# A change to a kernel

A Trainium2 kernel in raw Bass. Each change is traced through the code before it is run; then its result is given, and at the end why.

## The inputs

From the reference program:

~~~python
D_MODEL = 2048
BATCH = 1
SEQ = 256
DEPTH = 1
CTX_LEN = 256
GRID_W = 64
ATTN_HEADS = 8
ATTN_HEAD_DIM = 64
ATTN_VALUE_DIM = 2 * ATTN_HEAD_DIM
ATTN_WIDTH = ATTN_HEADS * ATTN_VALUE_DIM
QK_WIDTH = 2 * ATTN_HEADS * ATTN_HEAD_DIM
ROPE_THETA = 10000.0
Q_BLOCK = 128
POOL_WINDOWS = (2, 4, 8, 16)
POOL_GROUPS = len(POOL_WINDOWS)
POOL_WIDTH = D_MODEL // 2
POOL_GROUP_DIM = POOL_WIDTH // POOL_GROUPS
N_BRANCHES = 2
D_FF = 4 * D_MODEL
EPS = 1e-6
Q_OFF = 0
K_OFF = Q_OFF + QK_WIDTH
V_OFF = K_OFF + QK_WIDTH
P_OFF = V_OFF + ATTN_WIDTH
G_OFF = P_OFF + POOL_WIDTH
IN_WIDTH = G_OFF + N_BRANCHES * D_MODEL
DEPTH_2 = 2
N_MIXERS = 3
HEAD_DIM = 64
ROPE_DIM = HEAD_DIM // 4
ROPE_THETA_2 = 500000.0
NORM_EPS = 1e-5
A_HEADS = D_MODEL // HEAD_DIM
A_KV_HEADS = A_HEADS // 8
A_GROUP = A_HEADS // A_KV_HEADS
A_WIDTH = A_HEADS * HEAD_DIM
A_KV_WIDTH = A_KV_HEADS * HEAD_DIM
A_IN = 2 * A_WIDTH + 2 * A_KV_WIDTH
A_WINDOW = 128
A_QBLOCK = 128
B_HEADS = D_MODEL // HEAD_DIM
def setup_inputs(seed=0):
    out = dict(first_inputs(seed))
    for name, value in second_inputs(seed + 1).items():
        if name != "x":
            out[name + "_2"] = value
    return out
def setup_inputs(seed=0):
    import zlib
    import numpy as np
    out = dict(_drawn_inputs(seed))
    spreads = {}
    factors = {'q_norm_w': 4.414,
     'k_norm_w': 3.638,
     'lambda_q1': 8.0,
     'lambda_q2': 3.935,
     'norm_w_2': 8.0,
     'final_norm_w_2': 2.784,
     'a_sinks_2': 8.0,
     'b_cmp_k_pos_2': 8.0,
     'b_cmp_k_w1_2': 3.632,
     'b_cmp_k_w2_2': 3.637,
     'b_cmp_v_pos_2': 6.603}
    for name, (base, spread) in spreads.items():
        noise = np.random.default_rng([zlib.crc32(name.encode()), seed]).standard_normal(out[name].shape)
        drawn = base * np.exp(spread * noise) if base else spread * noise
        out[name] = __import__('jax').numpy.asarray(drawn.astype(out[name].dtype))
    for name, factor in factors.items():
        out[name] = (out[name] * factor).astype(out[name].dtype)
    return out
~~~

## The kernel

This version passes the check below. Parts that the changes do not touch are left out, as marked.

~~~python
from contextlib import ExitStack
import concourse.bass as bass
import concourse.mybir as mybir
import numpy as np
F32, F32R, I32 = mybir.dt.float32, mybir.dt.float32r, mybir.dt.int32
ACT = mybir.ActivationFunctionType
ALU = mybir.AluOpType
AX = mybir.AxisListType
P = 128
D = 2048
KT = D // P
NW = 512
UK = 4
L = 256
# ... lines 15 to 19 left out
HD = 64
# ... lines 21 to 29 left out
UNIT, GROUP = {}, {}
UNITS = _g = 0
for _name, _nu, _ng in PHASES:
    UNIT[_name], GROUP[_name] = UNITS, _g
    UNITS, _g = UNITS + _nu, _g + _ng
FRONT = [("u", 0), ("u", 1), ("k", 0), ("k", 1), ("q", 0), ("q", 1), ("v", 0), ("v", 1)]
FRONT_COLS = {"q": 0, "k": W1, "v": 2 * W1, "u": 3 * W1}
# ... lines 37 to 57 stand in the diff
_b = 0
for _name, _nb in BUILDS:
    BUILD[_name] = _b
    _b += _nb
RMS = {"rows": 0, "att1": 1, "mlp": 25, "a": 27, "b": 28, "final": 29}
# ... lines 63 to 75 left out
def plus(base, step, i):
    return base if i is None else base + step * i
def dit_kernel(nc, a, out):
    ctx = ExitStack()
    sb = lambda n, s, d=F32: ctx.enter_context(nc.sbuf_tensor(n, s, d))
    sem = lambda n: ctx.enter_context(nc.semaphore(n))
    v3 = lambda ap, n: ap.rearrange("p (t n) -> p t n", n=n)
    raw = sb("raw", [P, 4, UK, NW])
# ... lines 84 to 89 left out
    qkv = sb("qkv", [P, 10240])
    with nc.sbuf_tensor("front", [P, 8192], F32), nc.sbuf_tensor("ghi", [P, KT, L], F32R) as ghi, \
# ... lines 92 to 97 left out
    res, rows, big = arena[:, 0:4096], arena[:, 4096:8192], arena[:, 8192:16384]
# ... lines 99 to 102 left out
    modcol = sb("modcol", [P, 64])
    scale_x, shift_x = sb("scale_x", [P, KT]), sb("shift_x", [P, KT])
    sel = sb("sel", [P, P + 2])
# ... lines 106 to 119 left out
    qkws = v3(big[:, 2688:2816], HD)
    rcos, rsin = v3(big[:, 2816:3200], HD), v3(big[:, 3200:3584], HD)
# ... lines 122 to 127 stand in the diff
    front_out = {("q", 0): qk6[:, 0:2], ("k", 0): qk6[:, 2:4], ("k", 1): qk6[:, 4:6], ("v", 0): v1[:, 0:2], ("v", 1): v1[:, 2:4],
                 ("u", 0): u_rows}
    gates = v3(big, 2 * D)
    dT = v3(res[:, 2048:4096], L)
    cflat = sb("cflat", [P, 2 * KT + 30])
    cvec = cflat[:, 0:2 * KT].rearrange("p (k c) -> p k c", c=2)
    band = rows[:, 2048:4096].rearrange("p (s g n) -> p s g n", s=2, g=4)
    poolw = big[:, 6144:8192].rearrange("p (g c n) -> p g c n", g=4, c=2)
    cosw, sinw = v3(tab[:, 0:384], HD), v3(tab[:, 384:768], HD)
    heads = v3(res[:, 0:2048], L)
    prob = v3(rows[:, 0:1024], NW)
    probT = rows[:, 1792:2304]
    slab2 = v3(rows[:, 0:768], P)
# ... lines 141 to 151 stand in the diff
    hid = v3(rows[:, 0:2048], W1)
    q2, z2 = v3(big[:, 0:4096], D), v3(big[:, 4096:8192], D)
# ... lines 154 to 156 left out
    norm, norm_q, norm_half = (silu_c[:, 0, 8 + T * n:8 + T * n + T] for n in range(3))
# ... lines 158 to 196 left out
    acc = ctx.enter_context(nc.psum_tensor("acc", [P, 4, NW], F32))
    turn = ctx.enter_context(nc.psum_tensor("turn", [P, 2, NW], F32))
    aux = ctx.enter_context(nc.psum_tensor("aux", [P, 2, NW], F32))
    aux_flat = aux[:, :, :].rearrange("p b n -> p (b n)")
    turn_flat = turn[:, :, :].rearrange("p b n -> p (b n)")
    raw_in = [sem(f"raw_in{i}") for i in range(4)]
    hi_ready, lo_ready = sem("hi_ready"), sem("lo_ready")
    units_used, cond_used, shared_done = sem("units_used"), sem("cond_used"), sem("shared_done")
    acc_freed = sem("acc_freed")
    turned = sem("turned")
    hi_rounded, xt_ready = sem("hi_rounded"), sem("xt_ready")
    act_chain, dve_chain = sem("act_chain"), sem("dve_chain")
    params_in, setup_turned, cols_ready = sem("params_in"), sem("setup_turned"), sem("cols_ready")
    silu_exp, modw_ready = sem("silu_exp"), sem("modw_ready")
    sumsq_ready, mean_ready, rstd_ready = sem("sumsq_ready"), sem("mean_ready"), sem("rstd_ready")
    normed = sem("normed")
    modcol_ready, modcol_taken = sem("modcol_ready"), sem("modcol_taken")
    modrow_ready, bias_in, c_in, rows_in = sem("modrow_ready"), sem("bias_in"), sem("c_in"), sem("rows_in")
    cond_ready, lam_done, sin_arg, sin_done = sem("cond_ready"), sem("lam_done"), sem("sin_arg"), sem("sin_done")
    lam_sum, half_set = sem("lam_sum"), sem("half_set")
    pool_in, pooled, pooled_copied = sem("pool_in"), sem("pooled"), sem("pooled_copied")
    slab_ready, slab_turned, slabT_ready = sem("slab_ready"), sem("slab_turned"), sem("slabT_ready")
# ... lines 219 to 225 stand in the diff
    x_in = [sem(f"x_in{n}") for n in range(4)]
    squared, res_done, norm_ready = (sem(n) for n in ("squared", "res_done", "norm_ready"))
    zeroed, q_roped, sinks_set = sem("zeroed"), sem("q_roped"), sem("sinks_set")
    gT_ready, gates_turned = sem("gT_ready"), sem("gates_turned")
    weighted, final_act, final_dve = sem("weighted"), sem("final_act"), sem("final_dve")
    masks_in, roped, dup_ready, norm_set = (sem(n) for n in ("masks_in", "roped", "dup_ready", "norm_set"))
    flat_turned, flat_copied, norm_turned, norm_copied = (sem(n) for n in (
        "flat_turned", "flat_copied", "norm_turned", "norm_copied"))
    scored, topped, sink_set, exped, weighed, summed, round_summed, taken, gate_tanh, o_ready, o_hi = (sem(n) for n in (
        "scored", "topped", "sink_set", "exped", "weighed", "summed", "round_summed", "taken", "gate_tanh", "o_ready", "o_hi"))
    probs_turned = sem("probs_turned0"), sem("probs_turned1")
    probsT_ready = sem("probsT_act"), sem("probsT_dve")
    cmp_scored, cmp_topped, cmp_exped, cmp_weighed, cmp_pT_ready, v_wide_ready = (sem(n) for n in (
        "cmp_scored", "cmp_topped", "cmp_exped", "cmp_weighed", "cmp_pT_ready", "v_wide_ready"))
    cmp_w_in, blk_ready, hid_ready = (sem(n) for n in ("cmp_w_in", "blk_ready", "hid_ready"))
    gelu_x, gelu_arg, gelu_tanh, gelu_done, hT_turned, hT_ready, cmp_out, cmp_stored = (sem(n) for n in (
        "gelu_x", "gelu_arg", "gelu_tanh", "gelu_done", "hT_turned", "hT_ready", "cmp_out", "cmp_stored"))
    gated, fin_in, out_sent = sem("gated"), sem("fin_in"), sem("out_sent")
    def front_destination(p):
        b, rows = FRONT_PRODUCTS[p % 12]
        name, j = FRONT[b]
        return front_out[name, rows][:, :, j * NW:(j + 1) * NW]
    def front_done(eng, p):
        (quarter, n) = divmod(p, 12)
        b, rows = FRONT_PRODUCTS[n]
        if FRONT[b][0] in "kv" and rows == 0:
            before = [c for c, r in FRONT_PRODUCTS[:n] if r == 0 and FRONT[c][0] in "kv"]
            eng.wait_ge(shared_done, 4 * quarter + len(before) + 1)
        else:
            eng.wait_ge(units_used, 2 * (8 * quarter + b) + 2)
    def chained(eng, signal):
        count = [0, 0]
        def link(ins, i=None):
            count[0] += 1
            ins.then_inc(signal, 1)
            eng.wait_ge(signal, plus(count[0], count[1], i))
        def looped(per, turns):
            count[1] = per
            start = count[0]
            def end():
                assert count[0] - start == per, (count[0] - start, per)
                count[0], count[1] = start + per * turns, 0
            return end
        return link, looped
# ... lines 270 to 276 stand in the diff
            count["load"], count[kind] = n + 1, count[kind] + 1
            if n >= 4:
# ... lines 279 to 305 stand in the diff
                    load_unit(w[k * 512:(k + 1) * 512, c0 + j * NW:c0 + (j + 1) * NW])
        def output_blocks(w):
            for n, k in OUT_ORDER:
                load_unit(w[k * 512:(k + 1) * 512, n * NW:(n + 1) * NW])
        for _ in range(CONDITIONS_FIRST):
            load_condition()
        for quarter in range(4):
            for name, j in FRONT:
                c0 = FRONT_COLS[name] + j * NW
# ... lines 315 to 342 left out
        for t, half, through, n in ((0, 0, final_act, 1), (0, 1, final_act, 2), (1, 0, final_dve, 1), (1, 1, final_act, 3)):
            cols = slice(half * W1, (half + 1) * W1)
            sp.wait_ge(through, n)
            sp.dma_start(out[t * P:(t + 1) * P, cols], rows3[:, t, cols]).then_inc(out_sent, 16)
        sp.wait_ge(out_sent, 64)
    @block.gpsimd
    def _(pool):
# ... lines 350 to 374 left out
        def root(n, width, i=None, per=0, first=0):
            pool.wait_ge(mean_ready, plus(n + 1, per, i))
# ... lines 377 to 384 left out
        with pool.Fori(0, HEADS1 - 1) as h:
            root(RMS["att1"] + 1, 12, h, 3)
            root_of_output(RMS["att1"] + 2, h)
# ... lines 388 to 395 stand in the diff
        for n in range(4):
            cols = slice(n * NW, (n + 1) * NW)
# ... lines 398 to 400 left out
        for t in range(T):
            root(RMS["mlp"] + t, 1, first=t)
        pool.wait_ge(xt_ready, BUILD["hidden"])
        pool.memset(yacc, 0.0).then_inc(zeroed, 1)
        pool.dma_start(gm_b, a["b_mod"][5 * D:6 * D].partition_broadcast(P)).then_inc(bias_in, 16)
        pool.dma_start(tab[:, 0:672], a["c_masks"]).then_inc(masks_in, 16)
        root(RMS["a"], 2)
        at = ATTN["a"]
# ... lines 409 to 435 left out
    def _(act):
        for signal in (head_sq, exp1):
            act.sem_inc(signal, 1)
        link, looped = chained(act, act_chain)
        def split_halves(first, n, i=None, per=0, loads=0):
            loads = loads or per
            for k, half in ((h // 2, h % 2) for h in range(first, first + n)):
                if k < UNITS:
                    n = LOAD_OF_UNIT[k]
                    if half == 0:
                        act.wait_ge(raw_in[n % 4], plus(16 * (n // 4 + 1), 4 * loads, i))
                    if k >= 2:
                        act.wait_ge(units_used, plus(2 * k - 3 + half, 2 * per, i))
                    on = slice(half * UK // 2, (half + 1) * UK // 2)
                    act.activation(whi[:, k % 2, on], raw[:, n % 4, on], ACT.Copy).then_inc(hi_ready, 1)
        def split(u, n, i=None, per=0, loads=0):
            split_halves(2 * u, 2 * n, i, per, loads)
        def group_done(last, i=None, per=0):
            act.wait_ge(units_used, plus(2 * last + 2, 2 * per, i))
        def banks(g):
            return acc[:, 2 * (g % 2):2 * (g % 2) + 2, :]
        def build(g, k, dst, scale=None, shift=None, i=None, per=0):
            bank = turn[:, g % 2, :]
            act.wait_ge(turned, plus(g + 1, per, i))
# ... lines 460 to 491 left out
        def front_build(n):
            quarter, rows, pair = n // 4, n // 2 % 2, n % 2
# ... lines 494 to 501 left out
            for c in range(2):
                kt = 4 * quarter + 2 * pair + c
# ... lines 504 to 512 left out
        act.activation(cols2[:, :], turn[:, 0, 0:V_END], ACT.Copy).then_inc(cols_ready, 1)
# ... lines 514 to 518 left out
        for quarter in range(4):
# ... lines 520 to 546 left out
        u0, g0 = UNIT["att"], GROUP["att"]
        def copy_pool(g):
# ... lines 549 to 552 left out
            ins.then_inc(y_ready, 1)
        def copy_head(h):
            act.wait_ge(head_turned, h + 1)
            act.activation(heads[:, h, :], aux[:, 1, 256:512], ACT.Copy, scale=cols2[:, V_SUBLN:V_SUBLN + 1]).then_inc(headT_ready, 1)
        def round_up(g):
            src = dT[:, 2 * g:2 * g + 2, :] if g < 4 else heads[:, 2 * g - 8:2 * g - 6, :]
            act.wait_ge(units_used, 2 * (UNIT["up"] - 4 + 2 * (g // 4) + 1) + 2)
            if g < 4:
                act.wait_ge(y_ready, g + 1)
            else:
                act.wait_ge(headT_ready, 2 * g - 6)
            act.activation(xhi[:, 2 * g:2 * g + 2, :], src, ACT.Copy).then_inc(up_hi, 1)
        for h in range(HEADS1):
            act.wait_ge(slab_turned, 1 + (h + 1))
            act.activation(slabT, aux_flat[:, 0:768], ACT.Copy).then_inc(slabT_ready, 1)
# ... lines 568 to 573 left out
            def copy_probs(t):
                act.wait_ge(attn_turned, plus(t + 1, T, h))
                act.activation(probT, aux[:, 0, :], ACT.Copy).then_inc(attnT_ready, 1)
# ... lines 577 to 592 stand in the diff
                for g in range(4):
# ... lines 594 to 604 stand in the diff
        round_up(7)
        def build_mix(i):
            for g in (2 * i, 2 * i + 1):
                build(BUILD["mix"] + g, mix_tile(2 * g), ghi, lambda k: 0.5)
        u0 = UNIT["up"]
# ... lines 610 to 614 left out
        def squares(n, group, junk, tiles=range(T)):
            cols = slice(n * NW, (n + 1) * NW)
            for t in tiles:
                if len(tiles) == 1 and t == 0:
                    act.wait_ge(first_rows_added, 1 if group < GROUP["mlp"] else 2)
# ... lines 620 to 623 left out
        def build_rows(g, t, k, dst):
            act.wait_ge(turned, BUILD["mlp"] + g + 1)
            if g >= 2:
                act.wait_ge(xt_ready, BUILD["mlp"] + g - 1)
# ... lines 628 to 632 left out
            act.activation(dst[:, k:k + 4, t * P:(t + 1) * P], v3(mtmp[:, g % 2, :], P), ACT.Copy).then_inc(hi_rounded, 1)
# ... lines 634 to 640 left out
        u0 = 2 * UNIT["mlp"]
# ... lines 642 to 654 left out
        def quarter(e, u0, b0, loads=16):
# ... lines 656 to 698 left out
        u0 = UNIT["a_in"]
# ... lines 700 to 777 left out
        u0, g0 = UNIT["b_att"], GROUP["b_att"]
# ... lines 779 to 846 left out
    def _(dve):
        dve.sem_inc(modcol_taken, 1)
        link, looped = chained(dve, dve_chain)
# ... lines 850 to 857 left out
        def split(u, n, i=None, per=0):
            split_halves(2 * u, 2 * n, i, per)
# ... lines 860 to 863 left out
        def build(g, k, hi, lo, scale=None, shift=False, i=None, per=0):
            dve.wait_ge(hi_rounded, plus(g + 1, per, i))
            bank = turn[:, g % 2, :]
# ... lines 867 to 893 left out
        def take_front_condition(m):
# ... lines 895 to 897 left out
            dve.tensor_copy(modcol[:, at:at + 8], aux[:, 1, 0:8]).then_inc(modcol_taken, 1)
            if shift:
                k0, k1 = 4 * quarter, 4 * quarter + 4
                dve.wait_ge(modcol_taken, 1 + m + 1)
# ... lines 902 to 914 left out
        def add_product(p):
# ... lines 916 to 918 left out
            dve.tensor_tensor(dst, banks(p), dst, ALU.add).then_inc(acc_freed, 1)
        def tables():
# ... lines 921 to 945 left out
            dve.tensor_scalar(angk, angk, -1.0, float(np.float32(np.pi / 2)), ALU.mult, ALU.add).then_inc(sin_arg, 1)
        halves = lambda x: x.rearrange("p s (c f two d) -> p s c f two d", c=2, f=2, two=2)
        pairs_of = lambda x: x.rearrange("p s (c d) -> p s c d", c=2)
        def mean_squares(h, i):
# ... lines 950 to 952 left out
            dve.tensor_scalar(mean[:, 0:12], mean[:, 0:12], 1.0 / HD, EPS1, ALU.mult, ALU.add).then_inc(mean_ready, 1)
        def prepare(h, i, root):
# ... lines 955 to 962 left out
                                            sw[:, :, :, two, :], ALU.mult)
# ... lines 964 to 969 stand in the diff
        split_halves(0, 1)
        front_build(1)
        split_halves(1, 3)
# ... lines 973 to 981 stand in the diff
                    front_build(4 * quarter + 2 + b)
# ... lines 983 to 990 left out
                if quarter == 1 and b == 1:
                    dve.wait_ge(lam_done, 1)
                    link(dve.tensor_tensor(lam[:, 4:5], lam[:, 2:3], lam[:, 3:4], ALU.subtract))
                    link(dve.tensor_scalar(lam[:, 5:6], lam[:, 4:5], LAM_INIT, None, ALU.add))
                if quarter == 3 and b == 5:
                    dve.wait_ge(acc_freed, 12 * quarter + 8)
# ... lines 997 to 1002 stand in the diff
            src = dT[:, 2 * g:2 * g + 2, :] if g < 4 else heads[:, 2 * g - 8:2 * g - 6, :]
            dve.tensor_tensor(xlo[:, 2 * g:2 * g + 2, :], src, xhi[:, 2 * g:2 * g + 2, :].bitcast(F32), ALU.subtract).then_inc(up_ready, 1)
        def head(h, i, last=False):
# ... lines 1006 to 1014 left out
            def output(t):
# ... lines 1016 to 1019 left out
                dve.tensor_scalar(mean_o, mean_o, 1.0 / VD, EPS1, ALU.mult, ALU.add).then_inc(mean_ready, 1)
# ... lines 1021 to 1038 left out
            else:
                for g in range(4):
# ... lines 1041 to 1048 stand in the diff
            end()
# ... lines 1050 to 1056 stand in the diff
        low_up(7)
# ... lines 1058 to 1088 stand in the diff
            cols = slice(i * NW, (i + 1) * NW)
            ga = (slice(D + i * NW, D + (i + 1) * NW), slice(i * NW, (i + 1) * NW))
            def gated_sum(n, dst):
                for t in range(T):
                    ins = dve.scalar_tensor_tensor(dst[:, t, :], gates[:, t, ga[n]], 1.0, acc[:, 2 * n + t, :], ALU.add, ALU.mult)
# ... lines 1094 to 1102 left out
            dve.tensor_tensor(rows3[:, :, cols], upa, upb, ALU.add).then_inc(acc_freed, 1)
            split(u0 + 5, 1)
        SUMMED_WITH = {3: 8, 4: 9, 6: 10, 7: 11, 8: 12, 10: 13, 11: 14, 12: 15}
        for n in range(4):
# ... lines 1107 to 1118 left out
            if n < 3:
                block(4 * n + 4)
# ... lines 1121 to 1127 stand in the diff
                link(dve.tensor_tensor(gated_out, banks(n), bc(ga_b[:, cols].unsqueeze(1), [P, T, NW]), ALU.mult))
                dve.wait_ge(x_in[n], 16)
                dve.tensor_tensor(res3[:, :, cols], res3[:, :, cols], gated_out, ALU.add).then_inc(acc_freed, 1)
# ... lines 1131 to 1136 left out
        def norm_rows(t, n):
            part = slice(n * NW, (n + 1) * NW)
            dve.wait_ge(rstd_ready, RMS["mlp"] + t + 1)
            dve.tensor_scalar(rows3[:, t, part], res3[:, t, part], rstd[:, t:t + 1], None, ALU.mult).then_inc(normed, 1)
        def build_rows(g, t, k):
            tok = slice(t * P, (t + 1) * P)
            dve.wait_ge(hi_rounded, BUILD["mlp"] + g + 1)
# ... lines 1144 to 1167 left out
        for g in range(4, 8):
            build(BUILD["mlp"] + g, 2 * g, xhi, xlo, shift=True)
            if g < 6:
                split_halves(2 * UNIT["mlp"] + g, 1)
        norm_a = lambda k: cols2[:, V_NORM_A + k:V_NORM_A + k + 1]
        norm_b = lambda k: cols2[:, V_NORM_B + k:V_NORM_B + k + 1]
        def quarter(e, u0, g0, b0, s0, last=False, conditions=False):
            def split_with_condition(u, k):
# ... lines 1176 to 1182 stand in the diff
                dve.tensor_tensor(part, part, part, ALU.mult).then_inc(squared, 1)
            def hidden(g):
                build(b0 + g, 2 * g, hhi, hlo, i=e, per=4)
# ... lines 1186 to 1203 left out
            for n in range(4):
# ... lines 1205 to 1214 left out
                part = yacc[:, :, cols]
                if n == 0:
# ... lines 1217 to 1223 stand in the diff
            if not last:
                split(u0 + 18, 1, e, 16)
        def norms(n, root):
            dve.wait_ge(sumsq_ready, 4 + 4 * T + T * n)
            dve.tensor_scalar(mean[:, 0:T], lam[:, 6:8], 1.0 / D, EPS2, ALU.mult, ALU.add).then_inc(mean_ready, 1)
            dve.wait_ge(rstd_ready, root + 1)
            dve.tensor_copy(norm[:, :], rstd[:, 0:T])
# ... lines 1231 to 1275 left out
        def attention(name):
# ... lines 1277 to 1281 left out
            def half_gate(g):
                group_done(UNIT[at["z"]] + 4 * g + 3)
                dve.wait_ge(norm_copied, z0 // KVG + 1)
                dve.tensor_tensor(v3(at["half"][g], L), acc[:, 2:4, :].rearrange("p b (c n) -> p (b c) n", c=2),
                                  bc(at["norm"].unsqueeze(1), [P, 4, L]), ALU.mult).then_inc(acc_freed, 1)
# ... lines 1287 to 1305 left out
            def weigh(q):
# ... lines 1307 to 1309 left out
                total = s8[:, q % 2, 0:4]
# ... lines 1311 to 1332 left out
            def outputs_low(n):
                g, t = divmod(n, T)
                tiles, tok = slice(4 * g, 4 * g + 4), slice(t * P, (t + 1) * P)
# ... lines 1336 to 1388 left out
        def add_output(name, n, tiles=slice(0, T)):
# ... lines 1390 to 1476 left out
    def _(pe):
        for signal, n in ((modcol_ready, 1), (slab_turned, 1)):
            pe.sem_inc(signal, n)
        def multiply(u, k, k_units, bank0, k_first=0, hi=xhi, lo=xlo, i=None, per=0, tiles=range(UK), used=True, tile=lambda kt: kt,
                     rows=range(T)):
            for kk in tiles:
                if kk % 2 == 0:
                    pe.wait_ge(lo_ready, plus(2 * u + 1 + kk // 2, 2 * per, i))
                kt = k_first + UK * k + kk
                w_hi, w_lo = whi[:, u % 2, kk], wlo[:, u % 2, kk]
                for t in rows:
                    bank = acc[:, bank0 + t, :]
# ... lines 1489 to 1496 left out
        def last_units(u, bank0, hi, lo, tile=lambda kt: kt, between=None):
            for t in range(T):
                for k, tiles in ((2, (0, 1, 2, 3)), (3, (0, 1)), (3, (2, 3))):
                    if between is not None and (t, k, tiles[0]) == (T - 1, 3, 2):
                        between()
                    mm = multiply(u + k - 2, k, 4, bank0, 0, hi, lo, tiles=tiles, tile=tile, rows=(t,), used=t == T - 1)
                if t == 0:
                    mm.then_inc(first_rows_done, 1)
        def product(u0, g, k_units, k_first=0, hi=xhi, lo=xlo, built=None, i=None, per=0, g_count=0, g_per=0):
            if g_count >= 2:
                pe.wait_ge(acc_freed, plus(g_count - 1, g_per, i))
            for k in range(k_units):
# ... lines 1509 to 1517 stand in the diff
                               start=k == 0, stop=k == 3, tile_position=(0, 32 * kk))
            mm.then_inc(cond_used, 1)
# ... lines 1520 to 1532 stand in the diff
                pe.wait_ge(xt_ready, n - 1)
            for k in range(2):
                for t in range(T):
                    kt = 4 * quarter + 2 * pair + k
                    mm = pe.transpose(turn[:, n % 2, k * L + t * P:k * L + (t + 1) * P], src[:, t, kt * P:(kt + 1) * P], ident[:, :])
            mm.then_inc(turned, 1)
        def turn_rows(name, src, pairs=range(8), i=None, per=0, ready=None):
            for g in pairs:
# ... lines 1541 to 1543 left out
                if n >= 2:
                    pe.wait_ge(xt_ready, plus(n - 1, per, i))
# ... lines 1546 to 1550 left out
        def built(name, i=None, per=0):
            return lambda k: pe.wait_ge(xt_ready, plus(BUILD[name] + 2 * k + 2, per, i))
# ... lines 1553 to 1572 left out
        pe.transpose(aux[:, 0, 0:P], vec1, ident[:, :]).then_inc(setup_turned, 1)
# ... lines 1574 to 1587 left out
        for p, (quarter, (b, rows)) in enumerate((q, x) for q in range(4) for x in FRONT_PRODUCTS):
# ... lines 1589 to 1591 left out
            for part in range(2):
                pe.wait_ge(xt_ready, 4 * quarter + 2 * rows + part + 1)
                hi, lo, k_first = (chi, clo, 0) if rows else (xhi, xlo, 4 * quarter)
                mm = multiply(u, 0, 1, 2 * (p % 2), k_first, hi, lo, tiles=(2 * part, 2 * part + 1), used=rows == shared)
            if shared and rows == 0:
# ... lines 1597 to 1602 stand in the diff
                    front_rows(4 * (quarter + 1) + 1)
                if rows == shared:
                    if b in (3, 5):
                        front_columns(2 * (quarter + 1) + (b == 5))
                    for _ in range(FRONT_CONDITIONS[b]):
                        front_condition(next_condition)
                        next_condition += 1
            elif rows == shared and b in (3, 4):
# ... lines 1611 to 1624 left out
        u0, g0 = UNIT["att"], GROUP["att"]
        def turn_head(h):
# ... lines 1627 to 1629 left out
            for t in range(T):
                mm = pe.transpose(aux[:, 1, 256 + t * P:256 + (t + 1) * P], orow[:, t, :], ident[:, :])
            mm.then_inc(head_turned, 1)
# ... lines 1633 to 1639 stand in the diff
                                   start=c == 0, stop=c == 1)
            mm.then_inc(y_done, 1)
        for h in range(HEADS1):
            def fill(k):
# ... lines 1644 to 1652 stand in the diff
                    on = slice(c * HD, (c + 1) * HD)
                    mm = pe.matmul(turn[:, c, :], slabT[on, t * P:(t + 1) * P], slabT[on, 256:768], start=True, stop=True)
                mm.then_inc(scores1, 1)
            def turn_probs(t):
                pe.wait_ge(attn1, plus(t + 1, T, h))
                for k in range(4):
                    mm = pe.transpose(aux[:, 0, k * P:(k + 1) * P], prob[:, 0, k * P:(k + 1) * P], ident[:, :])
                mm.then_inc(attn_turned, 1)
            def output(t):
# ... lines 1662 to 1665 left out
                for k in range(4):
                    mm = pe.matmul(aux[:, 1, 0:VD], probT[:, k * P:(k + 1) * P], v1[:, k, h * VD:(h + 1) * VD],
# ... lines 1668 to 1673 stand in the diff
            mm.then_inc(slab_turned, 1)
# ... lines 1675 to 1685 left out
            output(0)
# ... lines 1687 to 1707 stand in the diff
            pe.wait_ge(acc_freed, GROUP["up"] + 2 * i + 2)
            turn_rows("mix", rows3, (2 * i, 2 * i + 1))
        for i in range(4):
            for k in range(4):
                if k % 2 == 0:
                    pe.wait_ge(acc_freed, g0 + 2 * i + k // 2 - 1)
# ... lines 1714 to 1722 left out
        u0, g0 = UNIT["wo"], GROUP["wo"]
        for n in range(4):
            pe.wait_ge(acc_freed, g0 + n - 1)
# ... lines 1726 to 1733 left out
        def turn_tiles(g, t, k):
            pe.wait_ge(normed, 4 + 4 * t + k // 4 + 1)
            pe.wait_ge(xt_ready, BUILD["mlp"] + g - 1)
# ... lines 1737 to 1740 left out
        u0, g0 = UNIT["mlp"], GROUP["mlp"]
        def first_columns():
            def part(t, k, tiles):
                multiply(u0 + k, k, 4, 2 * (g0 % 2), tiles=tiles, rows=(t,), used=t == 1)
            def turn_pair(g):
                turn_rows("mlp", rows3, (g,), ready=lambda g: pe.wait_ge(normed, 8 + g // 2 + 1))
            turn_tiles(1, 0, 4)
            pe.wait_ge(acc_freed, g0 - 1)
            pe.wait_ge(xt_ready, BUILD["mlp"] + 1)
            part(0, 0, range(UK))
            turn_tiles(2, 1, 0)
            pe.wait_ge(xt_ready, BUILD["mlp"] + 2)
# ... lines 1753 to 1755 left out
            for k in range(2):
                pe.wait_ge(xt_ready, BUILD["mlp"] + 3 + k)
# ... lines 1758 to 1767 left out
        def quarter(e, u0, g0, b0, s0, first=False, last=False):
# ... lines 1769 to 1818 left out
        u0, g0 = UNIT["a_in"], GROUP["a_in"]
# ... lines 1820 to 1832 left out
        def multiply_gate(u, k, tiles):
            for kk in tiles:
                if kk % 2 == 0:
                    pe.wait_ge(lo_ready, 2 * u + 1 + kk // 2)
                kt = UK * k + kk
                for c in range(4):
                    bank = acc[:, 2 + c // 2, c % 2 * L:(c % 2 + 1) * L]
# ... lines 1840 to 1847 left out
        def multiply_out(name, i, tiles=range(UK)):
            n, k = OUT_ORDER[i]
            multiply(UNIT[name] + i, k, 4, 2 * ((GROUP[name] + n) % 2), 0, ghi, glo, tiles=tiles)
        def attention(name):
# ... lines 1852 to 1854 left out
            def fill(half):
                u, part = divmod(half, 2)
                tiles = (0, 1) if part == 0 else (2, 3)
# ... lines 1858 to 1914 left out
            def compressed(n):
                bank = aux[:, (n + 1) % 2, :]
# ... lines 1917 to 1975 left out
        through = lambda g: pe.wait_ge(acc_freed, GROUP["a_out"] + g // 2 + 1)
# ... lines 1977 to 1980 left out
        u0, g1 = UNIT["b_att"], GROUP["b_att"]
# ... lines 1982 to 1989 left out
        g0 = g1
        pe.wait_ge(acc_freed, g0 + 2)
        gates_bank = 2 * ((g0 + 3) % 2)
        u = u0 + 12
        for kt in range(KT):
            if kt % 8 == 0:
                pe.wait_ge(lo_ready, 2 * u + 1 + kt // 8)
# ... lines 1997 to 2038 left out
        for u in range(16):
            if u % 4 == 0:
                pe.wait_ge(acc_freed, g0 + 4 + u // 4 - 1)
# ... lines 2042 to 2052 left out
        last_units(UNIT["b_out"] + 14, 2 * ((GROUP["b_out"] + 3) % 2), ghi, glo)
    ctx.close()
# ... lines 2055 to 2061 stand in the diff
    for g, w in enumerate((2, 4, 8, 16)):
        for t in range(L):
# ... lines 2064 to 2067 left out
    half = HD // 2
    inv = (f(10000.0) ** (-np.arange(0, half, 2, dtype=f) / f(half))).astype(f)
# ... lines 2070 to 2074 left out
        for tiles in (slice(0, 2), slice(2, 4)):
# ... lines 2076 to 2118 left out
~~~

## The check

Each version is built for the chip and then run in the instruction-level simulator with its race detector on. The run must end, and the outputs must be finite and agree with the reference within bounds. A version can fail by a data race, a semaphore race, a deadlock, NaN or inf, wrong values, a read of memory that it has not written, or a refusal by the build. The simulator fills memory that was never written with NaN and refuses most reads of bytes that still belong to an earlier tile.

## Change 1, to the kernel above

~~~diff
--- before.py
+++ after.py
@@ -37,21 +37,29 @@
 FRONT_CONDITIONS = (1, 1, 2, 2, 2, 0, 0, 0)
 FRONT_PRODUCTS = [(b, rows) for b, (name, _) in enumerate(FRONT) for rows in range(2 if name in "kv" else 1)]
 CONDITIONS1 = 8
-COND = {"front": 0, "att": 32, "sums": 64, "mlp": 80}
 CONDITIONS_FIRST = 8
-CONDITIONS_AT = [n for _ in range(3) for n in FRONT_CONDITIONS] + 8 * [0] + 32 * [1]
+CONDITIONS_AT = [n for _ in range(3) for n in FRONT_CONDITIONS]
+SUM = {"norm": 0, "gates": 32, "mlp": 48}
+SUMS_BEFORE = 3 * [(0, 0, 1, 1, 1, 1, 1, 1)] + [(1, 1, 1, 1, 1, 1, 0, 0)]
+SUMS_AFTER = 3 * [(0, 0, 0, 0, 0, 0, 1, 1)] + [(0, 0, 1, 1, 0, 0, 0, 0)]
+SUM_COLUMNS = {(1, 0): 1, (2, 0): 3, (3, 0): 5, (0, 6): 0, (1, 6): 2, (2, 6): 4, (3, 4): 6, (3, 7): 7}
 CONDITIONS_UP, CONDITIONS_WO, CONDITIONS_MLP = (1, 3, 5, 7, 9, 11, 13, 15), (2, 3, 5, 6, 7, 9, 10, 11), (4, 6, 11, 13)
-CONDITIONS_LOADED = {u + 2: n for u, n in enumerate(CONDITIONS_AT)}
+LOADED_BEHIND = {u: [] for u in range(UNITS)}
+for _u in range(32):
+    LOADED_BEHIND[_u + 2] += SUMS_AFTER[_u // 8][_u % 8] * ["sum"] + (CONDITIONS_AT[_u] if _u < 24 else 0) * ["mod"]
+    LOADED_BEHIND[_u + 2] += (SUMS_BEFORE[(_u + 1) // 8][(_u + 1) % 8] if _u < 31 else 0) * ["sum"]
 for _name, _at in (("up", CONDITIONS_UP), ("wo", CONDITIONS_WO)):
     for _i in _at:
-        CONDITIONS_LOADED[UNIT[_name] + _i] = CONDITIONS_LOADED.get(UNIT[_name] + _i, 0) + 1
+        LOADED_BEHIND[UNIT[_name] + _i] += ["sum"]
 for _e in range(4):
-    CONDITIONS_LOADED.update({UNIT["mlp"] + 16 * _e + _i: 1 for _i in CONDITIONS_MLP})
+    for _i in CONDITIONS_MLP:
+        LOADED_BEHIND[UNIT["mlp"] + 16 * _e + _i] += ["sum"]
 LOADS = CONDITIONS_FIRST * ["mod"]
 for _u in range(UNITS):
-    LOADS += ["plain"] + CONDITIONS_LOADED.get(_u, 0) * ["mod"]
+    LOADS += ["plain"] + LOADED_BEHIND[_u]
 LOAD_OF_UNIT = [n for n, kind in enumerate(LOADS) if kind == "plain"]
 LOAD_OF_COND = [n for n, kind in enumerate(LOADS) if kind == "mod"]
+LOAD_OF_SUM = [n for n, kind in enumerate(LOADS) if kind == "sum"]
 BUILDS = [("front", 16), ("mix", 8), ("mlp", 8), ("hidden", 32),
           ("a", 8), ("b", 8)]
 BUILD = {}
@@ -122,6 +130,7 @@
     posf, ang, angk, invf = (v3(big[:, 3584 + 16 * n:3600 + 16 * n], ROT) for n in range(4))
     scale_ctx, shift_ctx = big[:, 3648:3664], big[:, 3664:3680]
     junk = big[:, 4096:6144]
+    norm_sums = res[:, 0:NW], rows[:, 0:NW]
     qk6 = v3(qkv[:, 0:6144], W1)
     v1 = v3(qkv[:, 6144:10240], W1)
     u_rows = v3(big[:, 6144:8192], W1)
@@ -141,11 +150,10 @@
     slab = v3(rows[:, 1024:1792], P)
     slabT = rows[:, 2304:3072]
     orow, osq = v3(rows[:, 3840:4096], VD), rows[:, 3200:3328]
-    modrow2 = rows[:, 3328:3840]
     upa, upb = v3(res[:, 0:1024], NW), v3(res[:, 1024:2048], NW)
     yacc = v3(big[:, 0:4096], D)
     gated_out = v3(qkv[:, 0:1024], NW)
-    cond_sum, ones = qkv[:, 4096:6144], qkv[:, 8704:8832]
+    cond_sum, ones = qkv[:, 4096:6144], sel[:, 0:P]
     mix_tile = lambda kt: 2 * (kt // 4) + kt % 2 + 8 * (kt % 4 // 2)
     ga_b, gm_b = qkv[:, 4096:6144], qkv[:, 6144:8192]
     gate_sum = (qkv[:, 8192:8704], qkv[:, 8832:9344])
@@ -219,7 +227,7 @@
     scores1, max1, exp1, attn1 = sem("scores1"), sem("max1"), sem("exp1"), sem("attn1")
     attn_turned, attnT_ready, head_out, head_done = sem("attn_turned"), sem("attnT_ready"), sem("head_out"), sem("head_done")
     head_sq = sem("head_sq")
-    cond_summed, ones_set = sem("cond_summed"), sem("ones_set")
+    cond_summed, norm_columns, norm_taken = sem("cond_summed"), sem("norm_columns"), sem("norm_taken")
     y_done, y_ready, head_turned, headT_ready, up_hi, up_ready = (sem(n) for n in (
         "y_done", "y_ready", "head_turned", "headT_ready", "up_hi", "up_ready"))
     first_rows_done, first_rows_added = sem("first_rows_done"), sem("first_rows_added")
@@ -270,7 +278,7 @@
     block = ctx.enter_context(nc.Block())
     @block.sync
     def _(sp):
-        count = {"load": 0, "plain": 0, "mod": 0}
+        count = {"load": 0, "plain": 0, "mod": 0, "sum": 0}
         def load(kind, src, narrow=False):
             n = count["load"]
             assert LOADS[n] == kind
@@ -279,27 +287,28 @@
                 before = LOADS[0:n - 3]
                 if before[-1] == "plain":
                     sp.wait_ge(lo_ready, 2 * before.count("plain"))
-                elif before.count("mod") <= COND["sums"]:
+                elif before[-1] == "mod":
                     sp.wait_ge(cond_used, before.count("mod"))
                 else:
-                    sp.wait_ge(cond_summed, before.count("mod") - COND["sums"])
+                    sp.wait_ge(cond_summed, before.count("sum"))
             to = raw[:, n % 4].rearrange("p k (c n) -> p (k c) n", n=P) if narrow else raw[:, n % 4]
             sp.dma_start(to, src.rearrange("(k p) n -> p k n", p=P)).then_inc(raw_in[n % 4], 16)
         def load_condition():
-            c = count["mod"]
-            k, b = c % 4, c // 4
-            if c < COND["att"]:
-                c0 = (0 if b % 2 else D) + b // 2 * NW
-            elif c < COND["sums"]:
-                c0 = 3 * D + (b - 8) * NW
-            else:
-                c0 = (2 * D, 5 * D)[(b - 16) // 4] + b % 4 * NW
+            k, b = count["mod"] % 4, count["mod"] // 4
+            c0 = (0 if b % 2 else D) + b // 2 * NW
             load("mod", a["w_mod"][k * 512:(k + 1) * 512, c0:c0 + NW])
+        def load_summed():
+            k, b = count["sum"] % 4, count["sum"] // 4
+            c0 = 3 * D + b * NW if b < 8 else (2 * D, 5 * D)[(b - 8) // 4] + b % 4 * NW
+            load("sum", a["w_mod"][k * 512:(k + 1) * 512, c0:c0 + NW])
         def load_unit(src, narrow=False):
             u = count["plain"]
             load("plain", src, narrow)
-            for _ in range(CONDITIONS_LOADED.get(u, 0)):
-                load_condition()
+            for kind in LOADED_BEHIND[u]:
+                if kind == "mod":
+                    load_condition()
+                else:
+                    load_summed()
         def column_blocks(w, blocks, c0=0):
             for j in range(blocks):
                 for k in range(4):
@@ -388,8 +397,6 @@
             root_of_output(RMS["att1"] + 3, h)
         root_of_output(RMS["att1"] + 22)
         root_of_output(RMS["att1"] + 23)
-        pool.wait_ge(modcol_taken, 1 + CONDITIONS1 + 8)
-        pool.memset(ones, 1.0).then_inc(ones_set, 1)
         pool.wait_ge(acc_freed, GROUP["up"] + 4)
         pool.dma_start(ga_b, a["b_mod"][2 * D:3 * D].partition_broadcast(P)).then_inc(bias_in, 16)
         pool.wait_ge(acc_freed, GROUP["wo"])
@@ -577,16 +584,16 @@
             def copy_output(t):
                 act.wait_ge(head_out, plus(t + 1, T, h))
                 act.activation(orow[:, t, :], aux[:, 1, 0:VD], ACT.Copy).then_inc(head_sq, 1)
-            split(u0 + 2, 1, h, 4, 8)
+            split(u0 + 2, 1, h, 4)
             exponentials(0)
             if h < 4:
                 copy_pool(h)
-            split(u0 + 3, 1, h, 4, 8)
+            split(u0 + 3, 1, h, 4)
             copy_probs(0)
             if h:
                 copy_head(h - 1)
             exponentials(1)
-            split(u0 + 4, 1, h, 4, 8)
+            split(u0 + 4, 1, h, 4)
             copy_output(0)
             copy_probs(1)
             if h == HEADS1 - 1:
@@ -594,11 +601,8 @@
                     round_up(g)
             group_done(u0 + 3, h, 4)
             act.activation(gates[:, :, h * NW:(h + 1) * NW], banks(0), ACT.Tanh, scale=0.5).then_inc(acc_freed, 1)
-            act.wait_ge(modcol_ready, 1 + plus(CONDITIONS1, 1, h))
-            act.wait_ge(cond_used, plus(COND["att"] + 4, 4, h))
-            act.activation(modrow2, acc[:, 2, :], ACT.Copy).then_inc(modrow_ready, 1)
             copy_output(1)
-            split(u0 + 5, 1, h, 4, 8)
+            split(u0 + 5, 1, h, 4)
         for g in range(4, 7):
             round_up(g)
         copy_head(7)
@@ -964,6 +968,29 @@
             link(ins, i)
             link(dve.tensor_tensor(pairs_of(slab), pairs_of(slab), bc(cosw.unsqueeze(2), [P, 6, 2, HD]), ALU.mult), i)
             dve.tensor_tensor(slab, slab, slab2, ALU.add).then_inc(slab_ready, 1)
+        def sum_rows(total, c, k, tiles, i=None):
+            n = LOAD_OF_SUM[c]
+            if tiles[0] == 0:
+                dve.wait_ge(raw_in[n % 4], plus(16 * (n // 4 + 1), 80, i))
+            for kk in tiles:
+                kt = UK * k + kk
+                x = cflat[:, 2 * kt:2 * kt + 1]
+                if kt == 0:
+                    ins = dve.tensor_scalar(total, raw[:, n % 4, kk], x, None, ALU.mult)
+                else:
+                    ins = dve.scalar_tensor_tensor(total, raw[:, n % 4, kk], x, total, ALU.mult, ALU.add)
+                if kk < UK - 1:
+                    link(ins, i)
+            if tiles[-1] == UK - 1:
+                ins.then_inc(cond_summed, 1)
+                dve.wait_ge(cond_summed, plus(c + 1, 4, i))
+        norm_summed = 0
+        def sum_for_norm(count):
+            for c in range(norm_summed, norm_summed + count):
+                if c >= 8 and c % 4 == 0:
+                    dve.wait_ge(norm_columns, c // 4 - 1)
+                sum_rows(norm_sums[c // 4 % 2], SUM["norm"] + c, c % 4, range(UK))
+            return norm_summed + count
         take_front_condition(0)
         take_front_condition(1)
         front_build(0)
@@ -973,9 +1000,11 @@
         for quarter in range(4):
             for b in range(8):
                 products = [12 * quarter + p for p, (c, _) in enumerate(FRONT_PRODUCTS) if c == b]
+                norm_summed = sum_for_norm(SUMS_BEFORE[quarter][b])
                 if quarter and len(products) == 2:
                     add_product(products[0])
                 split(8 * quarter + b + 2, 1)
+                norm_summed = sum_for_norm(SUMS_AFTER[quarter][b])
                 if quarter:
                     add_product(products[-1])
                 if b < 2:
@@ -997,6 +1026,8 @@
                     mean_squares(0, None)
                 if quarter == 3 and b == 6:
                     prepare(0, None, RMS["att1"] + 1)
+        dve.wait_ge(norm_columns, 8)
+        dve.tensor_copy(modcol[:, :], aux[:, 1, 8:72]).then_inc(norm_taken, 1)
         u0 = UNIT["att"]
         def low_up(g):
             dve.wait_ge(up_hi, g + 1)
@@ -1041,8 +1072,6 @@
                     low_up(g)
             split(u0 + 5, 1, h, 4)
             output(1)
-            dve.wait_ge(modcol_ready, 1 + plus(CONDITIONS1 + 1, 1, h))
-            dve.tensor_copy(modcol[:, bass.ds(h * 8, 8)], acc[:, 3, 0:8]).then_inc(modcol_taken, 1)
         with dve.Fori(0, HEADS1 - 1) as h:
             end = looped(14, HEADS1 - 1)
             head(h, h)
@@ -1050,7 +1079,7 @@
         head(HEADS1 - 1, None, last=True)
         for g in range(4, 7):
             low_up(g)
-        dve.wait_ge(modcol_taken, 1 + CONDITIONS1 + 8)
+        dve.wait_ge(norm_taken, 1)
         link(dve.tensor_tensor(scale_x[:, :], mc[:, 0, 16:32], cols1[:, 64:80], ALU.add))
         link(dve.scalar_tensor_tensor(scale_x[:, :], scale_x[:, :], 1.0, cols2[:, V_NORM2:V_NORM2 + KT], ALU.add, ALU.mult))
         dve.tensor_tensor(shift_x[:, :], mc[:, 0, 0:16], cols1[:, 48:64], ALU.add).then_inc(cond_ready, 1)
@@ -1058,31 +1087,15 @@
         def add_condition(b):
             if b % 4 == 0:
                 dve.wait_ge(bias_in, 16 * (b // 4 + 1))
-            dve.wait_ge(modcol_ready, 1 + CONDITIONS1 + 8 + b + 1)
+            dve.wait_ge(modcol_ready, 1 + CONDITIONS1 + b + 1)
             part = (ga_b, gm_b)[b // 4][:, (b % 4) * NW:(b % 4 + 1) * NW]
             dve.tensor_tensor(part, aux[:, 1 if b < 4 else b % 2, :], part, ALU.add).then_inc(modcol_taken, 1)
         def build_mix(i):
             for g in (2 * i, 2 * i + 1):
                 build(BUILD["mix"] + g, mix_tile(2 * g), ghi, glo, lambda k: 0.5)
-        def sum_rows(total, c, k, tiles, i=None):
-            n = LOAD_OF_COND[c]
-            if tiles[0] == 0:
-                dve.wait_ge(raw_in[n % 4], plus(16 * (n // 4 + 1), 80, i))
-            for kk in tiles:
-                kt = UK * k + kk
-                x = cflat[:, 2 * kt:2 * kt + 1]
-                if kt == 0:
-                    ins = dve.tensor_scalar(total, raw[:, n % 4, kk], x, None, ALU.mult)
-                else:
-                    ins = dve.scalar_tensor_tensor(total, raw[:, n % 4, kk], x, total, ALU.mult, ALU.add)
-                if kk < UK - 1:
-                    link(ins, i)
-            if tiles[-1] == UK - 1:
-                ins.then_inc(cond_summed, 1)
-                dve.wait_ge(cond_summed, plus(c - COND["sums"] + 1, 4, i))
         def split_and_sum(u, c):
             for half in range(2):
-                sum_rows(gate_sum[c // 4 % 2], COND["sums"] + c, c % 4, (2 * half, 2 * half + 1))
+                sum_rows(gate_sum[c // 4 % 2], SUM["gates"] + c, c % 4, (2 * half, 2 * half + 1))
                 split_halves(2 * u + half, 1)
         for i in range(4):
             u0 = UNIT["up"] + 4 * i
@@ -1121,7 +1134,7 @@
                 split_halves(2 * (u0 + 5), 1)
             if n > 1:
                 add_condition(n)
-            dve.wait_ge(modcol_taken, 1 + CONDITIONS1 + 8 + n + 1)
+            dve.wait_ge(modcol_taken, 1 + CONDITIONS1 + n + 1)
             cols = slice(n * NW, (n + 1) * NW)
             if n < 3:
                 group_done(u0 + 3)
@@ -1176,7 +1189,7 @@
                 for half in range(2):
                     split_halves(2 * u + half, 1, e, 16)
                     if conditions:
-                        sum_rows(cond_sum[:, bass.ds(e * NW, NW)], COND["mlp"] + k, k, (2 * half, 2 * half + 1), e)
+                        sum_rows(cond_sum[:, bass.ds(e * NW, NW)], SUM["mlp"] + k, k, (2 * half, 2 * half + 1), e)
             def square(n):
                 dve.wait_ge(acc_freed, plus(g0 + n + 1, 6, e))
                 part = hid[:, :, n * NW:(n + 1) * NW]
@@ -1217,7 +1230,7 @@
                     dve.wait_ge(zeroed, 1)
                 dve.tensor_tensor(part, banks(n), part, ALU.add).then_inc(acc_freed, 1)
                 if last:
-                    dve.wait_ge(modcol_taken, 1 + CONDITIONS1 + 16)
+                    dve.wait_ge(modcol_taken, 1 + CONDITIONS1 + 8)
                     dve.wait_ge(acc_freed, g0 + 2 + n + 1)
                     link(dve.tensor_tensor(part, part, bc(gm_b[:, cols].unsqueeze(1), [P, T, NW]), ALU.mult))
                     dve.tensor_tensor(res3[:, :, cols], res3[:, :, cols], part, ALU.add).then_inc(res_done, 1)
@@ -1509,9 +1522,9 @@
                 if built is not None:
                     built(k)
                 multiply(u0 + k, k, k_units, 2 * (g % 2), k_first, hi, lo, i, per)
-        def condition(c, k, bank, i=None, per=0, loads=0):
+        def condition(c, k, bank):
             n = LOAD_OF_COND[c]
-            pe.wait_ge(raw_in[n % 4], plus(16 * (n // 4 + 1), 4 * loads, i))
+            pe.wait_ge(raw_in[n % 4], 16 * (n // 4 + 1))
             for kk in range(UK):
                 kt = UK * k + kk
                 mm = pe.matmul(bank[32 * kk:32 * (kk + 1), :], cflat[:, 2 * kt:2 * kt + 32], raw[:, n % 4, kk],
@@ -1520,13 +1533,19 @@
         def front_condition(c):
             if c % 4 == 0:
                 pe.wait_ge(modrow_ready, c // 4)
-            condition(COND["front"] + c, c % 4, aux[:, 0, :])
+            condition(c, c % 4, aux[:, 0, :])
         def front_columns(m):
             pe.wait_ge(modrow_ready, m + 1)
             pe.wait_ge(modcol_taken, 1 + m)
             for s in range(4):
                 mm = pe.matmul(aux[:, 1, 2 * s:2 * s + 2], modrow1[:, s * P:(s + 1) * P], sel[:, P:P + 2], start=True, stop=True)
             mm.then_inc(modcol_ready, 1)
+        def norm_column(g):
+            pe.wait_ge(cond_summed, 4 * g + 4)
+            for s in range(4):
+                at = 8 + 8 * g + 2 * s
+                mm = pe.matmul(aux[:, 1, at:at + 2], norm_sums[g % 2][:, s * P:(s + 1) * P], sel[:, 0:2], start=True, stop=True)
+            mm.then_inc(norm_columns, 1)
         def front_rows(n):
             quarter, src, pair = n // 4, (res3, rows3)[n // 2 % 2], n % 2
             if n >= 2:
@@ -1597,6 +1616,8 @@
                 mm.then_inc(shared_done, 1)
             if b < 2:
                 front_rows(4 * quarter + 2 + b)
+            if rows == 0 and (quarter, b) in SUM_COLUMNS:
+                norm_column(SUM_COLUMNS[quarter, b])
             if quarter < 3:
                 if (b, rows) == (6, 0):
                     front_rows(4 * (quarter + 1))
@@ -1633,7 +1654,9 @@
         def pool_product(g):
             if g == 0:
                 pe.wait_ge(pool_in, 32)
-            pe.wait_ge(modcol_taken, 1 + CONDITIONS1 + g)
+                pe.wait_ge(acc_freed, g0)
+            else:
+                pe.wait_ge(y_ready, g)
             for d in range(2):
                 for c in range(2):
                     mm = pe.matmul(acc[:, 3, d * L:(d + 1) * L], poolw[:, g, c, d * P:(d + 1) * P], dT[:, 2 * g + c, :],
@@ -1644,9 +1667,6 @@
                 if k == 0:
                     pe.wait_ge(acc_freed, g0 + h - (h == 0))
                 multiply(u0 + k, k, 4, 0, i=h, per=4)
-                if (h, k) == (0, 0):
-                    pe.wait_ge(acc_freed, g0)
-                condition(COND["att"] + k, k, acc[:, 2, :], h, 4, 8)
             def scores(t):
                 pe.wait_ge(exp1, 1 + (plus(t, T, h)))
                 for c in range(2):
@@ -1668,6 +1688,8 @@
                                    start=k == 0, stop=k == 3)
                 mm.then_inc(head_out, 1)
             pe.wait_ge(slab_ready, h + 1)
+            if h == 0:
+                pe.wait_ge(norm_taken, 1)
             pe.wait_ge(head_sq, 1 + (2 * h))
             for s in range(6):
                 mm = pe.transpose(aux_flat[:, s * P:(s + 1) * P], slab[:, s, :], ident[:, :])
@@ -1687,21 +1709,11 @@
             turn_probs(1)
             fill(3)
             output(1)
-            pe.wait_ge(modrow_ready, plus(CONDITIONS1 + 1, 1, h))
-            pe.wait_ge(modcol_taken, 1 + plus(CONDITIONS1, 1, h))
-            if h < 4:
-                pe.wait_ge(y_ready, h + 1)
-            for s in range(4):
-                mm = pe.matmul(acc[:, 3, 2 * s:2 * s + 2], modrow2[:, s * P:(s + 1) * P], sel[:, P:P + 2],
-                               start=True, stop=True)
-            mm.then_inc(modcol_ready, 1)
         pe.wait_ge(acc_freed, GROUP["up"])
         u0, g0 = UNIT["up"], GROUP["up"]
         def sum_rows(b):
-            if b == 0:
-                pe.wait_ge(ones_set, 1)
-            pe.wait_ge(cond_summed, 4 * b + 4 if b < 4 else 32)
-            pe.wait_ge(modcol_taken, 1 + CONDITIONS1 + 8 + (b if b < 4 else b - 1))
+            pe.wait_ge(cond_summed, SUM["gates"] + (4 * b + 4 if b < 4 else 32))
+            pe.wait_ge(modcol_taken, 1 + CONDITIONS1 + (b if b < 4 else b - 1))
             total, bank = (gate_sum[b % 2], 1) if b < 4 else (cond_sum[:, (b - 4) * NW:(b - 3) * NW], b % 2)
             pe.matmul(aux[:, bank, :], ones, total, start=True, stop=True).then_inc(modcol_ready, 1)
         def turn_mix(i):
@@ -2055,7 +2067,7 @@
 def shape_constants():
     f = np.float32
     sel = np.zeros((P, P + 2), f)
-    sel[0::32, 0:P] = 1
+    sel[:, 0:P] = 1
     for c in range(2):
         sel[c::32, P + c] = 1
     band = np.zeros((L, 4, L), f)
~~~

### Trace

1. Diff in order.
   - Constants: `COND` goes; `SUM`, `SUMS_BEFORE`, `SUMS_AFTER`, `SUM_COLUMNS` and `LOADED_BEHIND` come, with a load kind "sum".
   - Buffers: `norm_sums = res[:, 0:NW], rows[:, 0:NW]`; `modrow2` goes; `ones` becomes `sel[:, 0:P]`.
   - Semaphores: `ones_set` goes; `norm_columns` and `norm_taken` come.
   - SP: the slot release for "sum" waits on `cond_summed`.
   - Pool: the ones memset goes.
   - ACT: `split` loses its 8 loads per head; the `modrow2` copy goes.
   - DVE: `sum_rows` moves up; `sum_for_norm` is called in the front loop; after it, a copy of `aux[:, 1, 8:72]` to `modcol`. `modcol_taken` and `modcol_ready` counts drop by 8.
   - PE: `norm_column` is new; `condition` leaves the head loop; `pool_product` waits change; a `norm_taken` wait comes before the slab transposes.
   - Host: `sel[:, 0:P] = 1` on all rows.

2. Load counts. `SUMS_BEFORE` gives 6 and `SUMS_AFTER` 2 for each of the first three quarters. The last quarter gives 6 + 2. That is 32 sums, `SUM["gates"]` = 32, then 16 gates to 48, then the mlp. Behind unit u+2 stand after[u], the mods, then before[u+1]. DVE consumes before[b], split(b+2), after[b]. The order agrees. In the heads only 4 loads per trip remain, which matches `split(..., h, 4)` with `loads = per`. No cycle shows.

3. The numbers of `norm_column`. With K = 128 rows, `norm_sums[...][:, s*P:(s+1)*P]` transposed times `sel[:, 0:2]` of ones gives each column's partition sum twice. It lands at 8 + 8g + 2s, so g = 0..7 fills 8..71, and the copy takes 8:72. Sum b < 8 loads from 3D + b*NW, shift then scale. `mc[:, 0, 0:16]` and `mc[:, 0, 16:32]` fit an interleaved layout. The old `sel` had only rows 0, 32, 64, 96 set. The two trailing columns used by `front_columns` are unchanged. Values agree.

4. Does `norm_sums` overwrite x in `res3` and ctx in `rows3` too early? `front_rows` reads `src[:, t, kt*P:...]` with kt = 4*quarter + 2*pair + k, so columns 0:512 belong to quarter 0. The first sum c = 0 is at quarter 0, b = 2. By then DVE has run `front_build(3)`, which waits for `hi_rounded`; that follows `turned` for builds 2 and 3. The transposes of quarter 0 have completed. The early end of the region closes.

5. Reuse of the two sum buffers. c = 8 waits `norm_columns` ≥ 1, c = 16 waits 3, c = 28 waits 6. PE issues column groups at (0,6), (1,0), (1,6), (2,0), (2,6), (3,0), (3,4), (3,7) in order 0..7. Group 5 comes at (3,0), after c = 23 of quarter 2, so c = 28 at quarter 3, b = 3 can pass. Group 6 at (3,4) needs `cond_summed` 28, reached after b = 2. Between sums these waits cover the buffers.

6. Late end of the region: who next writes `rows[:, 0:512]`? The last group, c = 28..31, goes to `norm_sums[7 % 2]` = `rows[:, 0:512]`. By hand in quarter 3: b = 2 sums 26 and 27, b = 3 sums 28 and 29, b = 4 sums 30, b = 5 sums 31. PE reads that buffer only in `norm_column(7)`, at `(3, 7): 7`, issued after the rows == 0 product of b = 7. Against that stands `slab2 = v3(rows[:, 0:768], P)`, over the same bytes 0:512. `prepare(0, None, RMS["att1"] + 1)` runs on DVE at `quarter == 3 and b == 6`. Its end is `dve.tensor_tensor(slab, slab, slab2, ALU.add)`, so `slab2` is filled with the rotated product (the `sw[...]` multiply) earlier in the same function, since it needs the root. The destination line itself is left out, but the final add admits no other filling time.

7. Does some wait put `prepare` behind `norm_column(7)`? On DVE, b = 6 comes with `split(32, 1)` and `add_product(products[-1])`, which is product 45, (b 6, rows 1). It follows PE's b = 6 work, not b = 7. `prepare`'s root needs Pool's `rstd_ready`, fed by `mean_squares` at b = 5. The first slab use of `slab_turned` is preloaded with 1 by PE. The wait `dve.wait_ge(norm_columns, 8)` stands after the whole quarter loop, so after `prepare`. The hunk next to `prepare` adds no wait inside it, and `norm_columns` did not exist before, so none can hide in its unchanged lines.
   On PE, product 46 waits on `acc_freed` for older products, then `norm_column(7)` waits `cond_summed` ≥ 32, which DVE gave at b = 5. No wait there holds off DVE's b = 6 writes. So the DVE write of `slab2` and the PE read of `rows[:, 0:512]` are unordered; the engines run in parallel and order only through semaphores, as the Trainium skill's architecture page states.

8. Second place: PSUM bank `aux[:, 1]`. `norm_column` writes columns 8 and up there, waiting only on `cond_summed`. `take_front_condition` reads `aux[:, 1, 0:8]` in the same bank. `front_columns` waits `modcol_taken` before its writes; `norm_column` does not. `norm_column(0)` at (0,6) follows `front_columns(3)` at b = 5, so the DVE read may be pending. The Trainium skill's PSUM page says a TensorE write and a VectorE read in one bank and quadrant at once raise a collision, at disjoint columns too. The calls of `take_front_condition` in the loop are left out, so this stays possible only.

9. Remaining places. `pool_product` waits `y_ready` g for g > 0 and `acc_freed` g0 for g = 0, enough for bank 3. The `norm_taken` wait precedes the slab transposes into `aux_flat[:, 0:768]`, which cover bank 1 columns 0:256, so the copy is protected. `ones` from `sel` is loaded at setup.

10. Weighing. The overwrite of `rows[:, 0:512]` by `prepare` while `norm_column(7)` still has to read it is unordered on every schedule. Wrong scale columns could follow from it, but the race detector should meet the unordered pair first. The bank 1 overlap points the same way. The forecast is a data race.

Verdict before the run: it fails with a data race (chance of passing: 8 in 100).

### Result

The version failed with a data race.

~~~text
PsumBankConflict: PSUM bank conflict (core 0): PE WRITE(aux) and the earlier DVE READ(aux) both use PSUM bank 7, partitions 0-31, and nothing orders them: the earlier instruction is DVE instruction #78 and engine PE is only synchronized with DVE instructions through #75.
Prior Instruction I-3992 : DVE TensorCopy wait:S[modcol_ready]>=5 out=[dt.float32@modcol_set+8:[[64, 128], [1, 8]]] in=[dt.float32@aux_set+512:[[1024, 128], [1, 8]]]  update:S[modcol_taken]++1
Current Instruction I-7818 :  PE Matmult wait:S[cond_summed]>=4 out=[dt.float32@aux_set+520:[[1024, 128], [1, 2]]] in=[dt.float32@sel_set:[[130, 128], [1, 2]], dt.float32@arena_set:[[16384, 128], [1, 128]]] start_tensor_calc=True stop_tensor_calc=True tile_size=(128, 128) tile_position=(0, 0) 
~~~

## Trying a fix

Step 8: `norm_column(0)`, waiting `cond_summed` 4, writes PSUM bank 7 beside DVE #78, the `modcol_ready` 5 read; it needs `modcol_taken`. Steps 6 and 7's `slab2` overwrite is cured too: `norm_column(7)` moves to b = 5, and DVE waits for `norm_columns` 8 before `mean_squares`.

~~~diff
--- before.py
+++ after.py
@@ -43,5 +43,5 @@
 SUMS_BEFORE = 3 * [(0, 0, 1, 1, 1, 1, 1, 1)] + [(1, 1, 1, 1, 1, 1, 0, 0)]
 SUMS_AFTER = 3 * [(0, 0, 0, 0, 0, 0, 1, 1)] + [(0, 0, 1, 1, 0, 0, 0, 0)]
-SUM_COLUMNS = {(1, 0): 1, (2, 0): 3, (3, 0): 5, (0, 6): 0, (1, 6): 2, (2, 6): 4, (3, 4): 6, (3, 7): 7}
+SUM_COLUMNS = {(1, 0): 1, (2, 0): 3, (3, 0): 5, (0, 6): 0, (1, 6): 2, (2, 6): 4, (3, 4): 6, (3, 5): 7}
 CONDITIONS_UP, CONDITIONS_WO, CONDITIONS_MLP = (1, 3, 5, 7, 9, 11, 13, 15), (2, 3, 5, 6, 7, 9, 10, 11), (4, 6, 11, 13)
 LOADED_BEHIND = {u: [] for u in range(UNITS)}
@@ -1023,4 +1023,5 @@
                     link(dve.tensor_scalar(lam[:, 5:6], lam[:, 4:5], LAM_INIT, None, ALU.add))
                 if quarter == 3 and b == 5:
+                    dve.wait_ge(norm_columns, 8)
                     dve.wait_ge(acc_freed, 12 * quarter + 8)
                     mean_squares(0, None)
@@ -1542,4 +1543,5 @@
             mm.then_inc(modcol_ready, 1)
         def norm_column(g):
+            pe.wait_ge(modcol_taken, 1 + min(4 + 2 * (g // 2), CONDITIONS1))
             pe.wait_ge(cond_summed, 4 * g + 4)
             for s in range(4):
~~~

The counts 5, 5, 7, 7, then 9 cover every `front_columns` issued before each `norm_column`, so its DVE read has ended. Sum 31 comes before DVE's b = 5 split, and PE reaches it after product 43, so the new waits close no visible cycle. The risk lies in left-out lines: where the later condition reads stand, and other uses of `aux` bank 1. The `slab2` race should be gone as well, so a pass is likelier than not. Chance of passing: 76 in 100.

The patched version passed the check.

The passing run confirms that the reported pair is ordered; the patched version was not run on a chip. The `modcol_taken` wait cures that fault. The run does not prove the `slab2` hunks, tried only together with it and resting on left-out lines of `prepare` and `mean_squares`. A wait just before `prepare` at b = 6 might serve instead, if the left-out lines of `mean_squares` do not write those bytes; it was not tried.

## Why change 1 failed

A wait orders only what its count covers, and PSUM is guarded by bank and quadrant. `front_columns` kept the rule through `modcol_taken`; `norm_column` had only the count of its sums.

A run on the chip would go wrong if the two overlap in time: the Trainium skill's PSUM page says that a colliding read mostly gets wrong data.

The trace in hindsight. The forecast's class was right, but it rested mainly on another cause. Step 8 named the reported pair and left it "possible only"; the message makes it definite.

Step 10 expected the detector to meet the `slab2` pair. It met `norm_column(0)` first, in quarter 0, long before quarter 3.

Step 6's "PE reads that buffer only in `norm_column(7)`" is literally false: groups 1, 3 and 5 also use `rows[:, 0:512]`.

Step 7's `slab2` race is likely but was never shown by a run, and rests partly on left-out lines of `prepare`, so step 10's "unordered on every schedule" says more than was shown. The patched version orders that pair as well, so its pass does not settle whether the race was there.

To carry over. When a new matmul writes spare columns of a PSUM bank that another engine also uses, check that waits order it against that engine's reads and writes anywhere in the same bank and quadrant, not only against the data it consumes.
